# A change to a kernel

A Trainium2 kernel in raw Bass. Each change is traced through the code before it is run; then its result is given, and at the end why.

## The inputs

From the reference program:

~~~python
D_MODEL = 1024
BATCH = 1
SEQ = 256
DEPTH = 1
MLA_HEADS = 8
MLA_NOPE = 64
MLA_ROPE = 32
MLA_V = 64
MLA_QK = MLA_NOPE + MLA_ROPE
MLA_Q_RANK = 256
MLA_KV_RANK = 128
RET_HEADS = 4
RET_DK = 64
RET_DV = 128
CHUNK = 128
Q_BLOCK = 128
D_FF = 4 * D_MODEL
ROPE_BASE = 10000.0
EPS = 1e-5
MLA_WIDTH = MLA_HEADS * MLA_V
RET_WIDTH = RET_HEADS * RET_DV
MIX_WIDTH = MLA_WIDTH + RET_WIDTH
ALPHA = (2.0 * DEPTH) ** 0.25
BETA = (8.0 * DEPTH) ** -0.25
IN_SPLITS = (MLA_Q_RANK, MLA_KV_RANK, MLA_ROPE,
             RET_HEADS * RET_DK, RET_HEADS * RET_DK, RET_WIDTH, RET_WIDTH)
IN_WIDTH = sum(IN_SPLITS)
IN_OFFSETS = tuple(int(v) for v in np.cumsum(IN_SPLITS)[:-1])
N_META = 16
DN_HEADS = 4
DN_HEAD_DIM = 128
DN_WIDTH = DN_HEADS * DN_HEAD_DIM
DN_CONV = 4
DN_CHUNK = 64
SB_HEADS = 8
SB_HEAD_DIM = 64
SB_WIDTH = SB_HEADS * SB_HEAD_DIM
SB_BLOCK = 128
N_BRANCH = 2
IN_COLS = 4 * DN_WIDTH + 2 * DN_HEADS + 3 * SB_WIDTH + N_BRANCH * D_MODEL
COL_DN_V0 = 2 * DN_WIDTH
def setup_inputs(seed=0):
    out = dict(first_inputs(seed))
    for name, value in second_inputs(seed + 1).items():
        if name != "x":
            out[name + "_2"] = value
    return out
def setup_inputs(seed=0):
    import zlib
    import numpy as np
    out = dict(_drawn_inputs(seed))
    spreads = {}
    factors = {'b_ada': 5.507,
     'mla_q_norm': 8.0,
     'w_uq': 5.159,
     'mla_kv_norm': 8.0,
     'ret_gn_g': 8.0,
     'ret_gn_b': 33.669,
     'ln2_b': 2.765,
     'meta_tokens_2': 4.302,
     'b_gate_2': 8.0,
     'dn_a_log_2': 4.862,
     'dn_norm_g_2': 8.0,
     'ln1_b_2': 2.687,
     'router_group_b_2': 28.537,
     'router_expert_b_2': 32.023,
     'ln2_b_2': 2.852}
    for name, (base, spread) in spreads.items():
        noise = np.random.default_rng([zlib.crc32(name.encode()), seed]).standard_normal(out[name].shape)
        drawn = base * np.exp(spread * noise) if base else spread * noise
        out[name] = __import__('jax').numpy.asarray(drawn.astype(out[name].dtype))
    for name, factor in factors.items():
        out[name] = (out[name] * factor).astype(out[name].dtype)
    return out
~~~

## The kernel

This version passes the check below. Parts that the changes do not touch are left out, as marked.

~~~python
from collections import namedtuple
from contextlib import ExitStack
import numpy as np
import concourse.bass as bass
from concourse import mybir
ALU = mybir.AluOpType
ACT = mybir.ActivationFunctionType
AX = mybir.AxisListType.X
F32 = mybir.dt.float32
I32 = mybir.dt.int32
P = 128
DM = 1024
KD = DM // P
T = 2
NT = T * P
EPS = 1e-5
ALPHA = 2.0 ** 0.25
# ... lines 18 to 22 left out
RH, RDK, RDV = 4, 64, 128
# ... lines 24 to 27 left out
META = 16
# ... lines 29 to 43 left out
AT = chunk_plan()
FIXED = 6
BIG = 2
KNOWN = FIXED + 2
# ... lines 48 to 67 left out
FIXED_END = AT["experts"] + 3 * FIXED // 2 + KNOWN - FIXED
# ... lines 69 to 99 left out
def const_array():
# ... lines 101 to 109 left out
    lg = np.log(1.0 - 2.0 ** (-5.0 - np.arange(RH)))
    sc = RDK ** -0.5
# ... lines 112 to 144 left out
def build(nc, IN, out):
    ctx = ExitStack()
    with ctx:
# ... lines 148 to 161 left out
        S = namedtuple("Semaphores", names)(*[ctx.enter_context(nc.semaphore("s_" + n)) for n in names])
        landed = [S.landed0, S.landed1, S.landed2, S.landed3, S.landed4, S.landed5, S.landed6, S.landed7,
                  S.landed8, S.landed9, S.landed10]
        psum = ctx.enter_context(nc.psum_tensor("psum", [P, 8, 512], F32))
# ... lines 166 to 168 left out
        rowB = sb("rowB", [P, 2, 2, DM])
        gnB = sb("gnB", [P, 2, RH * RDV])
        X = sb("X", [P, T, DM])
        hT = sb("hT", [P, KD, L2])
# ... lines 173 to 182 left out
        def arena(off, *shape):
            n = int(np.prod(shape))
            assert off + n <= SCR, (off, n)
            a = scr[:, off:off + n]
            if len(shape) == 2:
                return a.rearrange("p (a b) -> p a b", b=shape[1])
            if len(shape) == 3:
                return a.rearrange("p (a b c) -> p a b c", b=shape[1], c=shape[2])
            return a
        stat = small[:, 0:24].rearrange("p (t n s) -> p t n s", t=2, s=6)
        mv = small[:, 24:28].rearrange("p (t s) -> p t s", s=2)
# ... lines 194 to 250 left out
        SK = scr[:, 16896:17664].rearrange("p (j n q) -> p j n q", j=2, n=3)
# ... lines 252 to 286 left out
        b_ = lambda n: psum[:, n, :]
# ... lines 288 to 295 left out
        def tr_count(i, t):
            return 2 * (i - 1) + t + 1
# ... lines 298 to 331 left out
        def group_wait(eng, g):
            if ends_chunk(g):
                eng.wait_ge(S.used, GROUPS[g][0] + 1)
            else:
                eng.wait_ge(S.g2_mm, EARLY + sum(not ends_chunk(n) for n in range(g + 1)))
        def tok(t):
            return slice(0, META) if t == 2 else slice(META + t * P, META + (t + 1) * P)
# ... lines 339 to 360 left out
        def zk_at(h):
            return psum[:, ZB[h % 4], 0:384]
        osT = arena(10276 + 5 * 1088, 4, NT)
# ... lines 364 to 369 stand in the diff
        side_before = EARLY - 1 + sum(not ends_chunk(g) for g in range(len(GROUPS)))
        def side_wait(eng, i):
            if i == 0:
                eng.wait_ge(S.g2_mm, EARLY)
            elif i % 4 == 3:
                eng.wait_ge(S.used, AT["dn_z"] + i // 4 + 1)
            else:
                eng.wait_ge(S.g2_mm, side_before + 3 * (i // 4) + i % 4 + 1)
        def pe_side(pe, mm, i, ks=range(KD)):
            n = AT["dn_z"] + i // 4
            if i % 4 == 0:
                landed_wait(pe, n)
            earlier = [j for j in range(i) if SIDE_BANK[j] == SIDE_BANK[i]]
            if earlier:
                pe.wait_ge(S.side_ev, earlier[-1] + 1)
            w = ring_at(n).rearrange("p (k n) -> p k n", k=KD)
            o = psum[:, SIDE_BANK[i], 0:NT]
            for k in ks:
                if i < 4:
                    last = mm(o, hT[:, k, tok(i // 2)], w[:, k, (i % 2) * NT:(i % 2 + 1) * NT],
# ... lines 390 to 393 left out
            if KD - 1 in ks:
                last.then_inc(S.used if i % 4 == 3 else S.g2_mm, 1)
        def act_side(act, i):
# ... lines 397 to 403 left out
            ins.then_inc(S.side_ev, 1)
        def pe_second(pe, mm, transposes, out_proj, raw_transposes, keep_warm):
            tr = nc.tensor.transpose
            landed_wait(pe, AT["sb_qkv"] + 2)
# ... lines 408 to 422 left out
            for g, (n, m, form) in enumerate(GROUPS):
                if g == 0 or ends_chunk(g - 1):
                    landed_wait(pe, n)
# ... lines 426 to 441 left out
                last.then_inc(S.used if ends_chunk(g) else S.g2_mm, 1)
# ... lines 443 to 467 left out
            for t, b in enumerate((3, 7, 4)):
                if t == 0:
                    pe.wait_ge(S.side_ev, 1)
# ... lines 471 to 476 left out
            pe.wait_ge(S.side_ev, 4)
# ... lines 478 to 484 left out
            pe.wait_ge(S.side_ev, 5)
# ... lines 486 to 514 left out
            pe.wait_ge(S.side_ev, 7)
# ... lines 516 to 521 left out
            pe.wait_ge(S.side_ev, 10)
# ... lines 523 to 535 left out
            pe.wait_ge(S.side_ev, 12)
# ... lines 537 to 640 left out
            pe.wait_ge(S.side_ev, 15)
# ... lines 642 to 670 left out
            pe.wait_ge(S.side_ev, 16)
# ... lines 672 to 690 left out
            def branch(i, m, o, src):
# ... lines 692 to 694 left out
                last.then_inc(S.br_mm if m < KD - 1 else S.used, 1)
            def delta_branch(m):
                if m == 0:
                    landed_wait(pe, AT["branch"])
                if m == 1:
                    pe.wait_ge(S.side_ev, N_SIDE)
# ... lines 701 to 713 left out
            pe.wait_ge(S.side_ev, 18)
# ... lines 715 to 735 left out
            landed_wait(pe, AT["branch"] + 1)
            for m in range(KD):
                branch(1, m, psum[:, ZB[m // 2], m % 2 * NT:(m % 2 + 1) * NT], osT)
            pe.wait_ge(S.rt_x, 2)
# ... lines 740 to 746 stand in the diff
            act.wait_ge(S.g2_mm, 1)
            sc.copy(sbv[:, 0, :], b_(6)).then_inc(S.g2_ev, 1)
            act_side(act, 0)
# ... lines 750 to 754 left out
            def evac(g):
                group_wait(act, g)
                b = psum[:, g % 4, :]
                if g < 12:
                    ins = sc.copy(raw[:, g, 3:3 + L2], b[:, 0:L2])
                elif g < 20:
                    ins = sc.activation(sbT[:, g - 12, :], b[:, 0:L2], ACT.Copy, scale=SD ** -0.5 if g < 16 else 1.0)
                elif g < 21:
                    ins = sc.copy(sbv[:, 1, :], b)
                else:
                    ins = sc.copy(sbvm[:, :, :].rearrange("p a d -> p (a d)"), b[:, 0:P])
                ins.then_inc(S.g2_ev, 1)
            def norm_roots(first):
                for i in range(first, first + 4):
# ... lines 769 to 807 left out
            sc.copy(M2[0:META, 1024:1088], psum[0:META, 5, 0:64]).then_inc(S.rd_a, 1)
# ... lines 809 to 818 left out
            sc.copy(x8(M6)[HIGH, :, HIGH], two(0)[HIGH, :, HIGH]).then_inc(S.rd_a, 1)
# ... lines 820 to 852 left out
            log_keep(1)
            act_side(act, 19)
            weights(1)
# ... lines 856 to 869 stand in the diff
            act_experts(act, link, ln_sqrt)
        def dve_second(dve, v, link, chain, residual, normalise, to_hT, proj_wait):
            for a in (ba, dN, kdN):
# ... lines 873 to 938 left out
            v.tensor_tensor(kdN[0:META, 2, :], psum[0:META, 6, META - 1:64:META], dN[0:META, 2, :],
                            ALU.subtract).then_inc(S.dnp, 1)
# ... lines 941 to 952 left out
            for t in range(3):
                r = slice(0, META) if t == 2 else slice(0, P)
                n = META if t == 2 else P
                src = psum[r, t, :].rearrange("p (h d) -> p h d", d=P)
# ... lines 957 to 986 left out
            for r, n in ((1, 3), (2, 6), (3, 8)):
# ... lines 988 to 990 left out
                if r == 2:
                    dve.wait_ge(S.side_ev, 4)
# ... lines 993 to 1070 left out
            def branch_wait(i, m):
                if m < KD - 1:
                    dve.wait_ge(S.br_mm, i * (KD - 1) + m + 1)
                else:
                    dve.wait_ge(S.used, AT["branch"] + i + 1)
            def delta_branch_out(m):
                branch_wait(0, m)
                v.tensor_tensor(mrg[:, m, :], psum[:, 7 if m % 2 == 0 else 3, 0:NT], gat[:, m, :], ALU.mult)\
# ... lines 1079 to 1087 left out
            dve.wait_ge(S.side_ev, 4 + KD)
# ... lines 1089 to 1093 left out
            z_evac(0)
            delta_branch_out(2)
            keep(1, 3)
            keep(1, 4)
# ... lines 1098 to 1108 stand in the diff
            last.then_inc(S.rt_x, 1)
            dve.wait_ge(S.side_ev, N_SIDE + 1)
            for q in range(4):
                branch_wait(1, 2 * q + 1)
                v.tensor_tensor(mtmp[:, q % 2], b_(ZB[q]).rearrange("p (a b) -> p a b", a=2),
                                gat[:, 8 + 2 * q:10 + 2 * q, :], ALU.mult).then_inc(S.mg, 1)
                dve.wait_ge(S.mg, KD + q + 1)
# ... lines 1116 to 1134 stand in the diff
            link(v.scalar_tensor_tensor(X[:, 1, :], X[:, 1, :], mv[:, 1, 0:1], rowB[:, 0, 0, :], ALU.subtract, ALU.mult))
            dve.wait_ge(S.ln_s, ln_count(5, 1))
            link(v.reciprocal(rstd[:, 1:2], sd[:, 1:2]))
            def shift_rows(half):
                f = slice(half * 512, (half + 1) * 512)
                return v.scalar_tensor_tensor(X[:, 1, f], X[:, 1, f], rstd[:, 1:2], rowB[:, 0, 1, f], ALU.mult, ALU.add)
            shift_rows(0).then_inc(S.xn, 1)
            dve_experts(dve, v, link, chain, shift_rows)
        def pool_tail(pool, link, affine, rows):
            pool.wait_ge(S.on, 1)
            pool.dma_start(Rw, IN["router_w"].rearrange("p (k n) -> p k n", k=KD)).then_inc(S.in_rt, 16)
            pool.dma_start(rb, IN["router_b"].partition_broadcast(P)).then_inc(S.in_rt, 16)
            pool.wait_ge(S.in_rt, 32)
            pool.wait_ge(S.zo, 2)
            nc.gpsimd.tensor_tensor(RwG, Rw, V("g3").unsqueeze(2).broadcast_to([P, KD, 36]), ALU.mult)
            nc.gpsimd.tensor_tensor(RwB, Rw, V("b3").unsqueeze(2).broadcast_to([P, KD, 36]), ALU.mult).then_inc(S.rt_x, 1)
            pool.wait_ge(S.mgd, 4)
            rows(4, 0, S.in_row0)
            pool.dma_start(gain_rows, IN["rows"][5].rearrange("a (b n) -> (a b) n", n=NT)).then_inc(S.in_row1, 16)
            pool.wait_ge(S.in_row0, 48)
            pool.wait_ge(S.xn_tr, tr_count(4, 0))
            link(nc.gpsimd.tensor_tensor(X[:, 0, :], X[:, 0, :], rowB[:, 0, 0, :], ALU.mult))
# ... lines 1157 to 1163 stand in the diff
            pool_experts(pool, link, affine)
        gain_rows = sm2[0:8, 128:128 + NT]
# ... lines 1166 to 1175 stand in the diff
            return arena(off, T, *shape)
        lg = rt(0, NG)
        every = arena(8, T * NG, EG)
        gmx, ohg, gex, gsum = rt(80, 1), rt(84, NG), rt(92, NG), rt(100, 1)
        oh1, oh2, both_oh = (arena(5504 + 64 * n, T * NG, EG) for n in range(3))
        m1, m2, tall = (arena(104 + 8 * n, T * NG, 1) for n in range(3))
# ... lines 1182 to 1220 left out
        yg = rowB[:, 0, 0, :]
# ... lines 1222 to 1224 left out
        first = arena(6688, T, P)
# ... lines 1226 to 1232 left out
        last_row = [arena(n, 512) for n in (0, 512, 1312, 5408)]
        extra_slot = [arena(6944 + CH * n, CH) for n in range(WHOLE - RING)]
        combB = arena(1824, 2, NT)
        eg_s = rowB[:, 0, 0, :].rearrange("p (a b) -> p a b", a=2)
# ... lines 1237 to 1259 stand in the diff
                last = mm(counts, C("ones"), mem[:, t, :], start=(t == 0), stop=(t == T - 1))
            last.then_inc(S.lg_mm, 1)
            mm(psum[:, 5, 0:NE], C("sbmul"), mem[:, 0, :], start=True, stop=True)
# ... lines 1263 to 1267 left out
            last.then_inc(S.lg_mm, 1)
            keep_warm(6, 2)
            def rank_products():
                pe.wait_ge(S.cmb, 3)
                mm(psum[0:1, 5, ORDER_AT:ORDER_AT + RANKED], C("num")[0:RANKED, 0:1], at_rank, start=True, stop=True)
                mm(psum[:, 5, RANKS_AT:RANKS_AT + RANKED], C("ones")[0:RANKED, :], rank_diag, start=True, stop=True)\
                    .then_inc(S.lg_mm, 1)
# ... lines 1275 to 1292 left out
        def pe_gathered(pe, mm, keep_warm, rank_products, last_gains):
# ... lines 1294 to 1304 left out
            def next_tokens():
# ... lines 1306 to 1308 left out
                last.then_inc(S.lg_mm, 1)
            def full_table():
# ... lines 1311 to 1313 left out
                last.then_inc(S.lg_mm, 1)
# ... lines 1315 to 1334 left out
            def gate_up(p):
                group = GROUPS_E[p]
                w = P // len(group)
                for e in group:
                    if GATE[e] != LAST_GATES[1]:
                        landed_wait(pe, GATE[e])
# ... lines 1341 to 1347 left out
                for k in range(KD):
                    if p == 0 and k == 4:
                        pe.wait_ge(S.xgv, 1)
                    if p == NP - 1 and k == KD // 2:
                        landed_wait(pe, LAST_GATES[1])
                    for i, e in enumerate(group):
                        last = mm(psum[i * w:(i + 1) * w, 2, :], xg[p % 2][:, k, i * w:(i + 1) * w],
                                  block_of(GATE[e], k), start=(k == 0), stop=(k == KD - 1))
                        if k == KD - 1:
                            last.then_inc(S.used, 1)
                    if p == 0 and k in (0, 1, 3, 5):
                        last.then_inc(S.lg_mm, 1)
# ... lines 1360 to 1389 left out
            def down(p, halves=(0, 1)):
                group = GROUPS_E[p]
                w = P // len(group)
                if p < NP - 1:
                    for e in group[::2]:
                        landed_wait(pe, DOWN[e])
# ... lines 1396 to 1398 left out
                for half in halves:
                    if p == NP - 1:
                        landed_wait(pe, DOWN[group[2 * half]])
                    for f in range(2):
                        for i, e in enumerate(group):
# ... lines 1404 to 1406 left out
                            if half == 1 and f == 1 and e % 2:
                                last.then_inc(S.used, 1)
# ... lines 1409 to 1430 left out
        def pe_dense(pe, mm):
# ... lines 1432 to 1435 left out
            last.then_inc(S.xn_tr, 1)
# ... lines 1437 to 1442 left out
            def down(s):
                e = TURNS[s]
                n = DOWN[e]
                landed_wait(pe, n)
                if e in GROUPS_E[-1]:
                    landed_wait(pe, n + 1 if e in GROUPS_E[-1][:2] else n - 1)
# ... lines 1449 to 1455 left out
                last.then_inc(S.used if e % 2 else S.d_mm, 1)
            def gate_up(s):
                e = TURNS[s]
                n = GATE[e]
                landed_wait(pe, n)
                if n == LAST_GATES[0]:
                    landed_wait(pe, LAST_GATES[1])
# ... lines 1463 to 1467 left out
                for i in range(2):
                    for f in range(2):
                        for k in range(KD):
# ... lines 1471 to 1473 left out
                            if s == 2 and i == f == k == 0:
                                last.then_inc(S.lg_mm, 5)
                last.then_inc(S.used, 1)
# ... lines 1477 to 1499 left out
        def gains_out(act, q):
            act.wait_ge(S.gains, q + 1)
            nc.scalar.copy(last_row[q], b_(3)).then_inc(S.gains_v, 1)
# ... lines 1503 to 1505 left out
        def act_gathered(act):
            def gathered(p):
                act.wait_ge(S.xg, p + 2 if p else 1)
                nc.scalar.copy(xg[p % 2][:, 0:4, :].rearrange("p k n -> p (k n)"), b_(0)).then_inc(S.xgv if p else S.eg, 1)
            gathered(0)
            for p in range(NP):
                act.wait_ge(S.used, GATE[GROUPS_E[p][-1]] + 1)
# ... lines 1513 to 1517 left out
                if p < NP - 1:
                    act.wait_ge(S.used, DOWN[GROUPS_E[p][-1]] + 1)
# ... lines 1520 to 1528 left out
        def act_dense(act):
            act.wait_ge(S.xn_tr, 10)
            nc.scalar.copy(hT[:, :, tok(1)], psum[:, 2:4, :].rearrange("p a (k n) -> p (a k) n", n=P)).then_inc(S.hT, 1)
            act.wait_ge(S.hrow, 32)
            for s, e in enumerate(TURNS):
# ... lines 1534 to 1536 left out
                nc.scalar.copy(combB[:, e % 2, :], psum[:, 2 * (e % 2), 0:NT]).then_inc(S.cB_ev, 1)
                act.wait_ge(S.used, GATE[e] + 1)
                nc.scalar.activation(eg_s[:, e % 2, :], b_(2 * (e % 2)), ACT.Silu).then_inc(S.eg, 1)
            for q in range(4):
                gains_out(act, q)
        def dve_experts(dve, v, link, chain, shift_rows):
# ... lines 1543 to 1550 stand in the diff
            link(v.scalar_tensor_tensor(by_tile[:, 1, :], raw_logits[:, NG:36], rstd[:, 1:2], shift[:, NG:36],
                                        ALU.mult, ALU.add))
            gl = lg[:, :, :]
            def group_choice():
                yield v.tensor_reduce(gmx, gl, AX, ALU.max)
                yield v.tensor_tensor(ohg, gl, gmx.broadcast_to([P, T, NG]), ALU.is_equal)
                yield v.tensor_tensor(ohg, ohg, C("tie", 0, NG).unsqueeze(1).broadcast_to([P, T, NG]), ALU.mult)
                yield v.tensor_reduce(tq, ohg, AX, ALU.max)
                yield v.tensor_tensor(ohg, ohg, tq.broadcast_to([P, T, NG]), ALU.is_equal)
                yield v.tensor_tensor(gex, gl, gmx.broadcast_to([P, T, NG]), ALU.subtract)
            def first_max(x, mx, oh, other):
# ... lines 1562 to 1564 left out
                link(v.tensor_tensor(oh, x, mx.broadcast_to([P, T * NG, EG]), ALU.is_equal))
                next(other, None)
                link(v.tensor_tensor(oh, oh, C("tie", 0, EG).unsqueeze(1).broadcast_to([P, T * NG, EG]), ALU.mult))
# ... lines 1568 to 1570 left out
                link(v.tensor_tensor(oh, oh, tall.broadcast_to([P, T * NG, EG]), ALU.is_equal))
# ... lines 1572 to 1580 left out
            v.tensor_tensor(mem[:, :, :].rearrange("p t (g e) -> p (t g) e", g=NG), both_oh,
                            in_group.broadcast_to([P, T * NG, EG]), ALU.mult).then_inc(S.cmb, 1)
# ... lines 1583 to 1599 left out
            dve.wait_ge(S.lg_mm, 4)
# ... lines 1601 to 1605 left out
            dve.wait_ge(S.lg_mm, 5)
# ... lines 1607 to 1640 left out
            dve.wait_ge(S.lg_mm, 6)
# ... lines 1642 to 1669 left out
            def mean_and_gain(t):
                link(half_stats(t, 1))
                v.bn_aggr(mv[:, t, :], stat[:, t, :, :].rearrange("p n s -> p (n s)")).then_inc(S.ln_v, 1)
                dve.wait_ge(S.ln_v, ln_count(6, t))
# ... lines 1674 to 1702 left out
        def dve_gathered(dve, v, choice_weights):
# ... lines 1704 to 1745 left out
            dve.wait_ge(S.lg_mm, 9)
# ... lines 1747 to 1755 left out
            def picks(p):
                shift = past[:, 12:16]
# ... lines 1758 to 1769 left out
            for p in range(NP):
# ... lines 1771 to 1777 left out
                if p >= 2:
                    dve.wait_ge(S.used, DOWN[GROUPS_E[p - 2][-1]] + 1)
                v.tensor_copy(turned[p % 2], psum[:, 3, 0:256]).then_inc(S.cTv, 1)
                if p == 0:
                    dve.wait_ge(S.lg_mm, 12)
# ... lines 1783 to 1788 left out
                dve.wait_ge(S.used, DOWN[GROUPS_E[p][-1]] + 1)
# ... lines 1790 to 1827 left out
        def pool_dense(pool):
            for s in range(NE):
                pool.wait_ge(S.eu, s + 1)
                pool.wait_ge(S.cB_ev, s + 1)
                if s >= 4:
                    if s % 2:
                        pool.wait_ge(S.used, DOWN[TURNS[s - 4]] + 1)
# ... lines 1835 to 1852 left out
        def ring_at(n):
            assert slots[n] < WHOLE
            return ring[:, slots[n], :] if slots[n] < RING else extra_slot[slots[n] - RING]
# ... lines 1856 to 1878 left out
        def landed_wait(eng, n):
            eng.wait_ge(landed[slots[n]], sum(16 * transfers(m) for m in range(n + 1) if slots[m] == slots[n]))
        @block.sync
        def _(sp):
            sp.dma_start(X[:, :, :], IN["x"].rearrange("(t p) d -> p t d", p=P)).then_inc(S.in_x, 16)
            sp.dma_start(C("ident"), IN["consts"][:, 0:P]).then_inc(S.in_cst, 16)
            sp.dma_start(crow, IN["c_row"]).then_inc(S.in_cst, 16)
            sp.dma_start(col[:, :], IN["cols"]).then_inc(S.in_col, 16)
# ... lines 1887 to 1891 left out
            def pieces():
                a, b = PIECED
                sp.wait_ge(S.perm, 1)
                first_gate, second_gate = expert(gate_of[a]), expert(gate_of[b])
                for i, (lo, hi) in enumerate(SLOT_PIECES):
                    if i < 4:
                        sp.wait_ge(S.lg_mm, (7, 8, 10, 11)[i])
                    else:
                        sp.wait_ge(S.used, AT["experts"] + 2)
# ... lines 1901 to 1903 left out
            def last_downs():
                numbers = [expert(e) for e in GROUPS_E[-1]]
                for half in range(2):
                    for e, number in zip(GROUPS_E[-1], numbers):
                        a = (e % 2) * (CH // 2) + half * (CH // 4)
                        sp.dma_start(ring_at(DOWN[e])[:, a:a + CH // 4],
                                     IN["downs"][bass.ds(number, 1), :, half * (CH // 4):(half + 1) * (CH // 4)])\
                            .then_inc(landed[slots[LAST_DOWN[half]]], 16)
            def last_gates():
                numbers = [expert(gate_of[n]) for n in LAST_GATES]
                for half in range(2):
                    f = slice(half * (CH // 2), (half + 1) * (CH // 2))
                    for n, number in zip(LAST_GATES, numbers):
                        sp.dma_start(ring_at(n)[:, f], IN["gates"][bass.ds(number, 1), :, f])\
                            .then_inc(landed[slots[LAST_GATES[half]]], 16)
            for n in LOADS:
# ... lines 1920 to 1923 left out
                if n == 2:
                    sp.dma_start(metaX, IN["meta"]).then_inc(S.in_meta, 16)
                earlier = [m for m in range(n) if slots[m] == slots[n]]
                if earlier:
                    sp.wait_ge(S.used, earlier[-1] + 1)
# ... lines 1929 to 1934 stand in the diff
                                sp.wait_ge(S.cmb, 1)
                            elif i == 2:
                                sp.wait_ge(S.affine, 4)
                                sp.wait_ge(S.afv, 1)
                            elif i == 3:
                                sp.wait_ge(S.perm, 1)
                        sp.dma_start(words, IN["stream"][n][:, a * 512:b * 512]).then_inc(landed[slots[n]], 16)
# ... lines 1942 to 1947 left out
                elif n in gate_of:
                    g = expert(gate_of[n])
                    for words, a, b in parts(n):
                        sp.dma_start(words, IN["gates"][bass.ds(g, 1), :, a * 512:b * 512]).then_inc(landed[slots[n]], 16)
# ... lines 1952 to 1964 left out
            for n in range(2 * T):
                t, f = n // 2, slice(n % 2 * 512, (n % 2 + 1) * 512)
                sp.wait_ge(S.xn, 10 + n + 1)
                sp.dma_start(out[t * P:(t + 1) * P, f], X[:, t, f]).then_inc(S.out_done, 16)
            sp.wait_ge(S.out_done, 16 * 2 * T)
        @block.gpsimd
        def _(pool):
            chain = [0]
            def link(ins):
                chain[0] += 1
                ins.then_inc(S.pool, 1)
                pool.wait_ge(S.pool, chain[0])
            def rows(i, buf, sem):
                pool.dma_start(rowB[:, buf, :, :], IN["rows"][i].partition_broadcast(P)).then_inc(sem, 16)
            pool.dma_start(posi[:, :], IN["pos"]).then_inc(S.in_pos, 16)
            landed_wait(pool, AT["head"])
            pool.dma_start(cst[:, P:], IN["consts"][:, P:]).then_inc(S.in_pos, 16)
            def affine(i, count):
                buf = i % 2
                pool.wait_ge((S.in_row0, S.in_row1)[buf], 16 * (i // 2 + 1))
                pool.wait_ge(S.xn_tr, tr_count(count, 1))
# ... lines 1986 to 1988 left out
                nc.gpsimd.tensor_tensor(X[:, :, :], X[:, :, :], b, ALU.add).then_inc(S.affine, 1)
            pool.wait_ge(S.used, 5)
# ... lines 1991 to 2024 left out
            pool.wait_ge(S.xn_tr, tr_count(2, 1))
            for n, op in enumerate((ALU.mult, ALU.add)):
                for m in range(KD):
                    f = slice(m * P, (m + 1) * P)
                    last = nc.gpsimd.tensor_tensor(X[:, :, f], X[:, :, f], rowB[:, 1, n:n + 1, f].broadcast_to([P, T, P]), op)
# ... lines 2030 to 2037 left out
        def _(pe):
# ... lines 2039 to 2043 left out
            def transposes(i, first=0, end=T):
                for t in range(first, end):
                    if i == 2 and t == 1:
                        ada(10)
                        pe.wait_ge(S.y_read, 1)
                        ada(11, 0, 5)
                    elif i not in (1, 4) and t == 1:
                        keep_warm(4, 3)
                    pe.wait_ge(S.xn, xn_count(i, t))
                    for k in range(KD):
# ... lines 2054 to 2078 stand in the diff
                last.then_inc(S.xn_tr, 1)
            def ada(c, first=0, end=KD):
                n = ada_chunk(c)
                if first == 0:
                    landed_wait(pe, n)
                w = ring_at(n).rearrange("p (k m q j) -> p k q m j", k=KD, m=4, q=4)
                for k in range(first, end):
# ... lines 2086 to 2089 left out
                if end == KD:
                    last.then_inc(S.used, 1)
# ... lines 2092 to 2097 left out
            def proj(k, c, t):
                a, b = PROJ[c]
                return mm(psum[:, 2 * c + t, 0:b - a], hT[:, k, tok(t)], ring_at(AT["head"] + k)[:, 2048 + a:2048 + b],
                          start=(k == 0), stop=(k == KD - 1))
            TAIL = 6
            for k in range(TAIL):
                landed_wait(pe, AT["head"] + k)
# ... lines 2105 to 2108 left out
                last.then_inc(S.used, 1)
            def proj_tail(c):
                for t in range(T):
                    for k in range(TAIL, KD):
                        if c == PROJ_ORDER[0] and t == 0:
                            landed_wait(pe, AT["head"] + k)
                        pe.wait_ge(S.hk, k + 1)
                        last = proj(k, c, t)
                        if c == PROJ_ORDER[-1] and t == 1:
                            last.then_inc(S.used, 1)
# ... lines 2119 to 2262 left out
            for half in range(2):
                landed_wait(pe, AT["w_out"] + half)
# ... lines 2265 to 2272 left out
            w_out(0, 0, b_(4)).then_inc(S.yh, 1)
            pe.wait_ge(S.mod_ev, 6)
            w_out(0, 1, b_(5)).then_inc(S.yh, 1)
            gate_rows(0, 16, 2)
            w_out(1, 0, b_(6)).then_inc(S.used, 1)
            w_out(1, 1, psum[:, 7, 0:256], slice(0, 256))
            transposes(2, 0, 1)
            w_out(1, 1, psum[:, 4, 0:256], slice(256, 512)).then_inc(S.used, 1)
            transposes(2, 1)
            ada(11, 5)
            def ff1(f):
                n = AT["ffn"]
                if f == 0:
                    landed_wait(pe, n)
# ... lines 2287 to 2295 left out
                last.then_inc(S.used if f == 3 else S.ff_mm, 1)
            def first_product(j, i, frees=False):
# ... lines 2298 to 2303 left out
                for k in range(4):
                    last = mm(psum[:, 0, at * P:(at + 1) * P], lhsT[:, k, :], rhs[:, k, :],
                              start=(k == 0), stop=(k == 3))
                    if k == 0 and frees:
                        last.then_inc(S.used, 1)
                return last
            def ff2(j, products):
                n = ff2_chunk(j // 2)
                landed_wait(pe, n)
# ... lines 2313 to 2316 left out
                S1, S2, S3, S4 = SK[:, j % 2, 0, :], SK[:, j % 2, 1, :], SK3[:, j % 8, :], SK[:, j % 2, 2, :]
                T1, T2, T3, T4 = TWK[j % 2][0], TWK[j % 2][1], TK[:, j % 8, 0, :], TK[:, j % 8, 1, :]
                for i in products:
# ... lines 2320 to 2323 left out
                    if j == FT // 2 - 1:
                        last.then_inc(S.yh, 1)
# ... lines 2326 to 2329 left out
            for j in range(FIRST, FT // 2):
# ... lines 2331 to 2333 left out
                landed_wait(pe, ff1_chunk(j // 2))
# ... lines 2335 to 2355 left out
                if j % 2:
                    last.then_inc(S.used, 1)
# ... lines 2358 to 2360 left out
            for i in (7, 4):
                for j in range(8, 16):
# ... lines 2363 to 2365 left out
                    if i == 7 and j == 8:
                        last.then_inc(S.used, 1)
            pe_second(pe, mm, transposes, out_proj, raw_transposes, keep_warm)
        @block.scalar
        def _(act):
            chain = [0]
            def link(ins):
                chain[0] += 1
                ins.then_inc(S.act, 1)
                act.wait_ge(S.act, chain[0])
            def ln_sqrt(i, t):
                act.wait_ge(S.ln_v, ln_count(i, t))
                nc.scalar.activation(sd[:, t:t + 1], mv[:, t, 1:2], ACT.Sqrt, bias=epsc).then_inc(S.ln_s, 1)
            def features(i, t, ks, A1, B1):
                act.wait_ge(S.xn_tr, tr_count(i, t))
# ... lines 2381 to 2394 left out
            for t in range(T):
                act.wait_ge(S.xn_tr, tr_count(1, t))
# ... lines 2397 to 2407 left out
            nc.scalar.activation(sd[0:META, 0:1], mv[0:META, 0, 1:2], ACT.Sqrt, bias=epsc[0:META]).then_inc(S.meta_s, 1)
# ... lines 2409 to 2414 left out
            nc.scalar.copy(rqk[:, 1, :], b_(3)).then_inc(S.pj_ev_a, 1)
            act.wait_ge(S.pj_mm, 4)
            nc.scalar.copy(pj[:, 1, :], psum[:, 1, 0:416]).then_inc(S.pj_ev_a, 1)
# ... lines 2418 to 2516 left out
        def _(dve):
            chain = [0]
            def link(ins):
                chain[0] += 1
                ins.then_inc(S.dve, 1)
                dve.wait_ge(S.dve, chain[0])
# ... lines 2523 to 2528 left out
            def normalise(i, t, rows=None):
                dve.wait_ge(S.ln_s, ln_count(i, t))
                link(v.reciprocal(rstd[:, t:t + 1], sd[:, t:t + 1]))
                if rows is None:
                    v.tensor_scalar(X[:, t, :], X[:, t, :], mv[:, t, 0:1], rstd[:, t:t + 1],
                                    ALU.subtract, ALU.mult).then_inc(S.xn, 1)
                else:
                    link(v.scalar_tensor_tensor(X[:, t, :], X[:, t, :], mv[:, t, 0:1], rows[:, 0, :],
                                                ALU.subtract, ALU.mult))
                    v.scalar_tensor_tensor(X[:, t, :], X[:, t, :], rstd[:, t:t + 1], rows[:, 1, :],
                                           ALU.mult, ALU.add).then_inc(S.xn, 1)
# ... lines 2540 to 2703 left out
            def residual(t, gate, y_wait, alpha=ALPHA):
                for half in range(2):
                    y_wait(t, half)
                    f = slice(half * 512, (half + 1) * 512)
                    y = b_(4 + 2 * t + half)
                    if gate is not None:
                        link(v.tensor_tensor(Sb2[:, t, f], y, gtB[:, gate, f], ALU.mult))
                        y = Sb2[:, t, f]
                    link(v.scalar_tensor_tensor(X[:, t, f], X[:, t, f], alpha, y, ALU.mult, ALU.add))
                    last = v.bn_stats(stat[:, t, half, :], X[:, t, f])
                link(last)
                v.bn_aggr(mv[:, t, :], stat[:, t, :, :].rearrange("p n s -> p (n s)")).then_inc(S.ln_v, 1)
            def proj_wait(name, count):
                def wait(t, half):
                    if t == 0:
                        dve.wait_ge(S.yh, count + half)
                    else:
                        dve.wait_ge(S.used, AT[name] + half + 1)
                return wait
# ... lines 2723 to 2774 left out
            def token_sums(j):
                dve.wait_ge(S.ff_sq, 2 * j + 2 if j < FIRST else 2 * FIRST + j - FIRST + 1)
                (a11, a21), (a12, a22) = [[fTr[:, (2 * j + k) % 16, h * P:(h + 1) * P] for h in range(2)] for k in range(2)]
                S1, S2, S3, S4 = SK[:, j % 2, 0, :], SK[:, j % 2, 1, :], SK3[:, j % 8, :], SK[:, j % 2, 2, :]
# ... lines 2779 to 2952 left out
~~~

## The check

Each version is built for the chip and then run in the instruction-level simulator with its race detector on. The run must end, and the outputs must be finite and agree with the reference within bounds. A version can fail by a data race, a semaphore race, a deadlock, NaN or inf, wrong values, a read of memory that it has not written, or a refusal by the build. The simulator fills memory that was never written with NaN and refuses most reads of bytes that still belong to an earlier tile.

## Change 1, to the kernel above

~~~diff
--- before.py
+++ after.py
@@ -364,6 +364,12 @@
         gat = rowB[:, :, :, :].rearrange("p a b d -> p (a b d)").rearrange("p (g n) -> p g n", n=NT)
         mrg = arena(0, 8, NT)
         mtmp = arena(12452, 2, 2, NT)
+        TA, TB = arena(2048, 4, 512), arena(4096, 4, 512)
+        S1, S2, S3, S4 = (hT[:, 4 * (n % 2):4 * (n % 2) + 4, META + P * (n // 2):META + P * (n // 2 + 1)] for n in range(4))
+        OUT_BANK = {1: 4, 2: 0, 6: 2, 5: 6, 3: 1, 7: 4, 4: 7}
+        upper = rowB[:, 1, 0, 0:512]
+        def w_half(half):
+            return ring_at(AT["w_out2"] + half).rearrange("p (k n) -> p k n", k=KD)
         SIDE_BANK = [7, 2, 0, 1, 5, 6, 3, 7, 6, 7, 6, 7, 6, 7, 6, 7, 3, 7, 3, 3]
         N_SIDE = 4 + 2 * KD
         RAW_FROM = 16
@@ -740,7 +746,7 @@
             pe.wait_ge(S.mg, KD)
             mm(psum[:, 3, 0:72], C("ones"), router_sums.rearrange("p a n -> p (a n)"), start=True, stop=True)\
                 .then_inc(S.lg_mm, 1)
-            out_proj("w_out2", mrg, 5, S.mgd)
+            out_proj()
             pe_experts(pe, mm, raw_transposes, keep_warm)
         def act_second(act, link, ln_sqrt, act_hT):
             sc = nc.scalar
@@ -856,14 +862,16 @@
             act.wait_ge(S.side_ev, N_SIDE)
             late = gat[:, RAW_FROM - 4:2 * KD, :]
             sc.activation(late, late, ACT.Sigmoid).then_inc(S.side_ev, 1)
+            act.wait_ge(S.mgd, 6)
+            sc.copy(upper, b_(OUT_BANK[1])).then_inc(S.side_ev, 1)
             ln_sqrt(5, 0)
             act.wait_ge(S.xn_tr, tr_count(4, 0))
             for k in range(KD):
                 last = sc.activation(hT[:, k, tok(0)], psum[:, k // 4, (k % 4) * P:(k % 4 + 1) * P],
                                      ACT.Identity, bias=V("b3", k, k + 1), scale=V("g3", k, k + 1))
             last.then_inc(S.hT0, 1)
-            for half in range(2):
-                act.wait_ge(S.xn_tr, tr_count(4, 1) + half)
+            for half in (1, 0):
+                act.wait_ge(S.xn_tr, tr_count(4, 1) + 1 - half)
                 sc.copy(hT[:, 4 * half:4 * half + 4, tok(1)], b_(2 + half).rearrange("p (k n) -> p k n", n=P))\
                     .then_inc(S.hT, 1)
             ln_sqrt(5, 1)
@@ -1098,11 +1106,20 @@
             delta_branch_out(3)
             for j in range(4):
                 mask(1, j)
+            for half in range(2):
+                landed_wait(dve, AT["w_out2"] + half)
+            w0, w1 = w_half(0), w_half(1)
+            def first_sum(j):
+                return v.tensor_tensor(TA[:, j, :], w1[:, 2 * j, :], w0[:, 2 * j, :], ALU.subtract)
             delta_branch_out(4)
+            first_sum(0)
             delta_branch_out(5)
+            first_sum(1)
             delta_branch_out(6)
+            first_sum(2)
             z_evac(1)
             delta_branch_out(7)
+            link(first_sum(3))
             dve.wait_ge(S.rt_x, 1)
             for n, rows in enumerate((RwG, RwB)):
                 last = v.tensor_reduce(router_sums[:, n, :], rows.rearrange("p k n -> p n k"), AX, ALU.add)
@@ -1116,19 +1133,65 @@
                 v.tensor_tensor(mrg[:, 2 * q:2 * q + 2, :], mrg[:, 2 * q:2 * q + 2, :], mtmp[:, q % 2],
                                 ALU.add).then_inc(S.mgd, 1)
             dve.wait_ge(S.affine, 3)
-            residual(0, None, proj_wait("w_out2", 10))
-            normalise(5, 0)
+            dve.wait_ge(S.mgd, 4)
+            even, odd = mrg[:, 0::2, :], mrg[:, 1::2, :]
+            link(v.tensor_tensor(S1, even[:, :, P:NT], odd[:, :, P:NT], ALU.add))
+            link(v.tensor_tensor(S2, S1, even[:, :, 0:P], ALU.subtract))
+            def second_sum(j):
+                v.tensor_tensor(TB[:, j, :], w1[:, 2 * j + 1, :], TA[:, j, :], ALU.subtract).then_inc(S.mgd, 1)
+            def with_product(t, half, n, alpha=1.0):
+                f = slice(half * 512, (half + 1) * 512)
+                return v.scalar_tensor_tensor(X[:, t, f], X[:, t, f], alpha, b_(OUT_BANK[n]), ALU.mult, ALU.add)
+            def with_upper(t, half, alpha=ALPHA):
+                f = slice(half * 512, (half + 1) * 512)
+                return v.scalar_tensor_tensor(X[:, t, f], X[:, t, f], alpha, upper, ALU.mult, ALU.add)
+            def statistics(t, half):
+                return v.bn_stats(stat[:, t, half, :], X[:, t, half * 512:(half + 1) * 512])
+            def spread_of(t):
+                v.bn_aggr(mv[:, t, :], stat[:, t, :, :].rearrange("p n s -> p (n s)")).then_inc(S.ln_v, 1)
+            second_sum(0)
+            dve.wait_ge(S.yh, 10)
+            with_product(0, 0, 1, ALPHA).then_inc(S.mgd, 1)
+            for j in range(1, 4):
+                second_sum(j)
+            v.tensor_tensor(S4, odd[:, :, 0:P], S2, ALU.subtract).then_inc(S.mgd, 1)
+            v.tensor_tensor(S3, even[:, :, 0:P], even[:, :, P:NT], ALU.subtract).then_inc(S.mgd, 1)
             dve.wait_ge(S.lg_mm, 1)
             v.tensor_scalar(less_mean, psum[:, 3, 0:36], -1.0, None, ALU.mult)
-            link(v.tensor_tensor(shift, psum[:, 3, 36:72], rb, ALU.add))
-            for half in range(2):
-                f = slice(half * 512, (half + 1) * 512)
-                dve.wait_ge(S.used, AT["w_out2"] + half + 1)
-                v.scalar_tensor_tensor(X[:, 1, f], X[:, 1, f], ALPHA, b_(6 + half), ALU.mult, ALU.add).then_inc(S.y_read, 1)
-                dve.wait_ge(S.y_read, half + 2)
-                last = v.bn_stats(stat[:, 1, half, :], X[:, 1, f])
-            link(last)
-            v.bn_aggr(mv[:, 1, :], stat[:, 1, :, :].rearrange("p n s -> p (n s)")).then_inc(S.ln_v, 1)
+            v.tensor_tensor(shift, psum[:, 3, 36:72], rb, ALU.add)
+            dve.wait_ge(S.mgd, 11)
+            dve.wait_ge(S.yh, 11)
+            link(with_product(0, 0, 2))
+            statistics(0, 0)
+            dve.wait_ge(S.yh, 12)
+            dve.wait_ge(S.side_ev, N_SIDE + 2)
+            v.tensor_tensor(upper, upper, b_(OUT_BANK[6]), ALU.add).then_inc(S.mgd, 1)
+            for j in range(4):
+                last = v.tensor_tensor(TB[:, j, :], w0[:, 2 * j + 1, :], TB[:, j, :], ALU.subtract)
+            last.then_inc(S.mgd, 1)
+            dve.wait_ge(S.yh, 13)
+            for j in range(4):
+                v.tensor_tensor(TA[:, j, :], w1[:, 2 * j + 1, :], w1[:, 2 * j, :], ALU.subtract).then_inc(S.mgd, 1)
+            dve.wait_ge(S.mgd, 17)
+            link(with_upper(0, 1))
+            link(with_product(0, 1, 5))
+            dve.wait_ge(S.yh, 14)
+            link(with_product(0, 1, 3))
+            link(statistics(0, 1))
+            spread_of(0)
+            with_product(1, 1, 5, ALPHA)
+            normalise(5, 0)
+            dve.wait_ge(S.yh, 15)
+            link(v.tensor_tensor(upper, upper, b_(OUT_BANK[7]), ALU.add))
+            with_upper(1, 1, 1.0).then_inc(S.y_read, 1)
+            with_upper(1, 0)
+            dve.wait_ge(S.y_read, 2)
+            link(statistics(1, 1))
+            dve.wait_ge(S.yh, 16)
+            with_product(1, 0, 4).then_inc(S.y_read, 1)
+            dve.wait_ge(S.y_read, 3)
+            link(statistics(1, 0))
+            spread_of(1)
             dve.wait_ge(S.ln_v, ln_count(5, 1))
             dve.wait_ge(S.in_row0, 48)
             dve.wait_ge(S.xn_tr, tr_count(4, 1) + 1)
@@ -1157,7 +1220,7 @@
             nc.gpsimd.tensor_tensor(X[:, 0, :], X[:, 0, :], rowB[:, 0, 1, :], ALU.add).then_inc(S.affine, 1)
             pool.wait_ge(S.affine, 4)
             pool.dma_start(hrows[0:P], X[:, 0, :]).then_inc(S.hrow, 16)
-            pool.wait_ge(S.used, AT["w_out2"] + 2)
+            pool.wait_ge(S.lg_mm, 3)
             link(nc.gpsimd.memset(xr[0], 0.0))
             pool.wait_ge(S.afv, 1)
             pool.dma_start(hrows[P:NT], X[:, 1, :]).then_inc(S.hrow, 16)
@@ -1166,10 +1229,10 @@
         lay = gnB[:, :, :].rearrange("p a b -> p (a b)")
         Rw = lay[:, 0:288].rearrange("p (k n) -> p k n", k=KD)
         rb = lay[:, 288:324]
-        RwG, RwB = (arena(4896 + 288 * n, KD, 36) for n in range(2))
-        router_sums = arena(5480, 2, 36)
-        less_mean, shift = arena(5700, 36), arena(5736, 36)
-        raw_logits = arena(5780, 36)
+        RwG, RwB = (arena(6180 + 288 * n, KD, 36) for n in range(2))
+        router_sums = arena(6756, 2, 36)
+        less_mean, shift = arena(6828, 36), arena(6864, 36)
+        raw_logits = arena(6900, 36)
         alpha_i = sm2[:, 0:128]
         NG, EG = 4, NE // 4
         def rt(off, *shape):
@@ -1237,23 +1300,23 @@
         eh_s = eg_s
         hid = arena(4896, 4, 512)
         def pe_experts(pe, mm, raw_transposes, keep_warm):
-            def logits(t, ks):
+            def logits(t, ks, first, final):
                 for k in ks:
                     if t == 0:
-                        last = mm(psum[:, 5, 0:36], hT[:, k, tok(0)], Rw[:, k, :], start=(k == 0), stop=(k == KD - 1))
+                        last = mm(psum[:, 1, 0:36], hT[:, k, tok(0)], Rw[:, k, :], start=(k == first), stop=(k == final))
                     else:
-                        last = mm(psum[:, 4, 0:36], hT[:, k, tok(1)], RwG[:, k, :], start=(k == 0), stop=(k == KD - 1))
-                if KD - 1 in ks:
+                        last = mm(psum[:, 4, 0:36], hT[:, k, tok(1)], RwG[:, k, :], start=(k == first), stop=(k == final))
+                if final in ks:
                     last.then_inc(S.lg_mm, 1)
             pe.wait_ge(S.in_rt, 32)
             pe.wait_ge(S.hT0, 3)
-            logits(0, range(4))
-            raw_transposes(1)
-            logits(0, range(4, KD))
+            logits(0, range(4), 0, 7)
+            raw_transposes(0)
+            logits(0, range(4, KD), 0, 7)
             pe.wait_ge(S.hT, 5)
-            logits(1, range(4))
+            logits(1, range(4, KD), 4, 3)
             pe.wait_ge(S.hT, 6)
-            logits(1, range(4, KD))
+            logits(1, range(4), 4, 3)
             keep_warm(6, 5)
             pe.wait_ge(S.cmb, 1)
             for t in range(T):
@@ -1543,8 +1606,8 @@
             dve.wait_ge(S.lg_mm, 2)
             dve.wait_ge(S.in_rt, 32)
             by_tile = every.rearrange("p (t g) e -> p t (g e)", t=T)
-            v.tensor_tensor(lg[:, 0, :], psum[:, 5, 0:NG], rb[:, 0:NG], ALU.add)
-            v.tensor_tensor(by_tile[:, 0, :], psum[:, 5, NG:36], rb[:, NG:36], ALU.add)
+            v.tensor_tensor(lg[:, 0, :], psum[:, 1, 0:NG], rb[:, 0:NG], ALU.add)
+            v.tensor_tensor(by_tile[:, 0, :], psum[:, 1, NG:36], rb[:, NG:36], ALU.add)
             dve.wait_ge(S.lg_mm, 3)
             link(v.scalar_tensor_tensor(raw_logits, less_mean, mv[:, 1, 0:1], psum[:, 4, 0:36], ALU.mult, ALU.add))
             v.scalar_tensor_tensor(lg[:, 1, :], raw_logits[:, 0:NG], rstd[:, 1:2], shift[:, 0:NG], ALU.mult, ALU.add)
@@ -1929,6 +1992,8 @@
                 if n == AT["experts"] + RING - 1:
                     sp.wait_ge(S.mgd, 4)
                 if n < FIXED_END:
+                    if n == FIXED_END - 2:
+                        sp.wait_ge(S.y_read, 3)
                     for i, (words, a, b) in enumerate(parts(n)):
                         if n == FIXED_END - 1:
                             if i == 1:
@@ -2054,25 +2119,31 @@
                         last = nc.tensor.transpose(psum[:, 2 * t + k // 4, (k % 4) * P:(k % 4 + 1) * P],
                                                    X[:, t, k * P:(k + 1) * P], C("ident"))
                     last.then_inc(S.xn_tr, 1)
-            def out_proj(name, src, norm, pairs):
+            def out_product(n, left, right, ready=None):
+                for j in range(4):
+                    if ready:
+                        pe.wait_ge(S.mgd, ready[j])
+                    last = mm(b_(OUT_BANK[n]), left(j), right(j), start=(j == 0), stop=(j == 3))
+                    if (n, j) in ((7, 0), (4, 0)):
+                        last.then_inc(S.used, 1)
+                    if n == 4 and j == 0:
+                        transposes(5, 0, 1)
+                    if n == 4 and j == 2:
+                        raw_transposes(1)
+                last.then_inc(S.yh, 1)
+            def out_proj():
                 for half in range(2):
-                    landed_wait(pe, AT[name] + half)
-                for t in range(T):
-                    for half in range(2):
-                        last_one = t == 1 and half == 1
-                        if last_one:
-                            transposes(norm, 0, 1)
-                        w = ring_at(AT[name] + half).rearrange("p (k n) -> p k n", k=KD)
-                        for k in range(KD):
-                            if t == 0 and half == 0 and k % 2 == 0:
-                                pe.wait_ge(pairs, k // 2 + 1)
-                            if last_one and k == 4:
-                                raw_transposes(0)
-                            last = mm(b_(4 + 2 * t + half), src[:, k, t * P:(t + 1) * P], w[:, k, :],
-                                      start=(k == 0), stop=(k == KD - 1))
-                        last.then_inc(S.yh if t == 0 else S.used, 1)
+                    landed_wait(pe, AT["w_out2"] + half)
+                w0, w1 = w_half(0), w_half(1)
+                out_product(1, lambda j: mrg[:, 2 * j, 0:P], lambda j: w0[:, 2 * j, :], (1, 2, 3, 4))
+                out_product(2, lambda j: mrg[:, 2 * j + 1, 0:P], lambda j: w0[:, 2 * j + 1, :])
+                out_product(6, lambda j: S2[:, j, :], lambda j: TB[:, j, :], (5, 7, 8, 9))
+                out_product(5, lambda j: S1[:, j, :], lambda j: TA[:, j, :])
+                out_product(3, lambda j: S4[:, j, :], lambda j: w1[:, 2 * j + 1, :], (10, 10, 10, 10))
+                out_product(7, lambda j: S3[:, j, :], lambda j: TA[:, j, :], (14, 15, 16, 17))
+                out_product(4, lambda j: mrg[:, 2 * j + 1, P:NT], lambda j: TB[:, j, :])
             def raw_transposes(half):
-                pe.wait_ge(S.y_read, half + 2)
+                pe.wait_ge(S.y_read, 3 - half)
                 for k in range(4 * half, 4 * half + 4):
                     last = nc.tensor.transpose(psum[:, 2 + half, (k % 4) * P:(k % 4 + 1) * P],
                                                X[:, 1, k * P:(k + 1) * P], C("ident"))
~~~

### Trace

1. Inventory of the diff.
   - Names: `TA` at arena 2048..4096, `TB` at 4096..6144; S1..S4 in `hT` token columns; `OUT_BANK`; `upper` = `rowB[:,1,0,0:512]`; `w_half`.
   - PE: `out_proj()` makes seven products. `raw_transposes` waits `y_read` 3-half. Logits of tile 0 move from bank 5 to bank 1, and tile 1 takes k 4..7 first.
   - ACT: copies bank 4 to `upper` after `mgd` 6, increments `side_ev`, and evacuates halves in order 1, 0.
   - DVE: weight sums, token sums, combinations, statistics; reads bank 1 for logits.
   - Pool: the memset waits `lg_mm` 3 in place of `used`. `RwG` and its neighbours move to 6180..6936.
   - SP: waits `y_read` 3 at `FIXED_END - 2`.

2. Is the algebra right? Let A11 and A12 be even and odd k of tokens 0, A21 and A22 those of tokens 1, with w0 and w1 as column halves. S1=A21+A22, S2=S1-A11, S4=A12-S2, S3=A11-A21. `TA`=B12-B11=T1, `TB`=B22-T1=T2, later `TB`=B21-T2=-T4 and `TA`=B22-B12=T3. Row 0 half 0 gets P1+P2. Half 1 gets `upper`(P1+P6)+P5+P3. Row 1 half 1 gets P5 + (P1+P6+P7). Row 1 half 0 gets the same `upper` + A22·(-T4). These are the four Winograd results. ALPHA enters each quarter of X once: `with_product(0,0,1,ALPHA)`, `with_upper(0,1)`, `with_product(1,1,5,ALPHA)` and `with_upper(1,0)`; the rest use 1.0.

3. `mgd` by count. The q loop gives 1..4, `second_sum(0)` 5, the first X update 6, `second_sum(1..3)` 7, 8, 9, S4 10, S3 11, the `upper` add 12, the last -T4 slice 13, and the T3 slices 14..17. PE waits (1,2,3,4), (5,7,8,9), 10 and (14..17). Each matches its operand. P5 needs T1 and S1: `link(first_sum(3))` and the link on S1 precede count 5. P4 needs -T4: count 13 lies below 17, which P7 waited for.

4. `yh` by count. The old wait was 10 for the first product, so P1=10, P2=11, P6=12, P5=13, P3=14, P7=15, P4=16. DVE waits 10 before reading bank 4, 11 before bank 0, 12 before bank 2, 13 before bank 6, 14 before bank 1, 15 before the second use of bank 4, and 16 before bank 7. All agree.

5. Are sums overwritten under a reader? `TB` becomes -T4 after `yh` 12, when P6 is complete. `TA` becomes T3 after `yh` 13, when P5 is complete. DVE reads T1 in `second_sum` before that, and `dve.wait_ge(S.mgd, 11)` passed. Both are ordered.

6. Bank 4 holds P1 and then P7. Can P7 land while ACT still copies P1? P7 waits `mgd` 14. Count 12 is behind `dve.wait_ge(S.side_ev, N_SIDE + 2)`, so the ACT copy is done, and DVE's own read is count 6. ACT starts only after `mgd` 6, so ACT and DVE do not meet in the bank either. The Trainium skill (PSUM page) makes even two simultaneous reads an error; here they are separated.

7. Other banks. P1 enters bank 4 after `mgd` 1, as the removed code did. P2, P6, P5, P3 and P4 start after `mgd` 4, when every branch result in `ZB` has been read. `transposes(5, 0, 1)` inside P4 writes banks 0 and 1. It waits for `xn`, issued after P2 and P3 were read. P4's open group is in bank 7, so the transposes clear no bits there. `raw_transposes(1)` writes bank 3, whose router sums DVE read before `y_read` 2. `raw_transposes(0)` writes bank 2 after `y_read` 3, and P6 was read long before. Bank 6 for `keep_warm(6, 5)`: both reads of P5 precede `y_read` 2. Logits in bank 1 follow `hT0` 3, so ACT has finished reading that bank. Logits in bank 4 follow `hT` 5, and P7 was read before `y_read` 2.

8. `y_read` base: PE waited 1 earlier. `with_upper(1,1,1.0)` makes 2 and `with_product(1,0,4)` makes 3. Raw half 1 waits 2 and half 0 waits 3. `xn_tr`: tile 0 gives 7, raw half 1 gives 8, raw half 0 gives 9. ACT waits 8 for half 1 and 9 for half 0. `hT` 5 then covers k 4..7, read first with start at k=4 and stop at k=3. DVE waits 9 before changing X tile 1.

9. Does the cycle P4 → transposes → DVE → ACT close? PE at P4 j=0 needs `xn`. DVE's `normalise(5,0)` needs `ln_s`, ACT needs `ln_v` from `spread_of(0)`, and that needs no `yh` count past 14. PE at j=2 needs `y_read` 2, which needs `yh` 15, already given. `yh` 16 comes after both. No cycle.

10. `hT` as scratch: S1 is k 0..3 and S2 k 4..7 in token block 0; S3 and S4 are in block 1, ending at column 272 = L2. The last earlier readers are the side products, finished since DVE waited `side_ev` N_SIDE+1. ACT rewrites block 0 after `xn_tr` 7, past P6 and P5, and block 1 after 8, past P3 and P7. DVE's read of S2 for S4 is count 10.

11. `upper` lies at flat 2048..2560 of rowB, which is `gat` 8 and 9, read at q=0. ACT writes it after `mgd` 6. Pool's `rows(4, 0, ...)` fills only rowB[:,0]. No overlap.

12. Same-engine DVE hazards, where the skill's VectorE page says the DRAIN does not make a read after write safe. S1 to S2 is linked. X(0,0) is covered by wait 11. `TB` in place: counts 5..9 lie under wait 11. `upper` is covered by wait 17, X(0,1) is linked at each step, and `with_product(1,1,5)` precedes the links in `normalise`. `with_upper(1,0)` precedes `link(statistics(1,1))`. The final X(1,0) is under `y_read` 3. `bn_aggr` follows linked statistics for both tiles.

13. Weight slots. `used` for w0 fires at P7 j=0, after count 14, so DVE's last w0 read (13) is done. For w1 it fires at P4 j=0, after count 17 and P3. Both are sound. SP's loads for the slots therefore cannot pass a reader, and the early DVE wait on `landed` cannot be overtaken by a later fill.

14. DVE now waits for both w_out2 chunks before `delta_branch_out(4)`. Could their loads need branch chunks freed by later DVE work? Only if the ring were three slots or fewer, branch being two chunks before. Side chunks are all used by m=1 (`side_ev` N_SIDE). RING is in a left-out line; a cycle is not shown.

15. Arena space. `TB` ends at 6144, `RwG`/`RwB` take 6180..6756, sums to 6828, less_mean to 6864, shift to 6900, raw_logits to 6936, and `extra_slot` starts at 6944. The scratch stays disjoint from the early loads. `first` at 6688..6944 overlaps, but its writers are left out; so are `xr`, the delta operand addresses and the occupants of 2048..4096 when `first_sum(0)` writes. Pool's wait on `lg_mm` 3 (router 1, logits 2 and 3) puts the memset after P4 and the `RwG` reads and needs nothing that Pool issues later. SP at `FIXED_END - 2` waits `y_read` 3, reached without that load.

16. Forecast. The printed lines leave no failure: algebra, counts, banks and slot release agree. The riskiest visible access is P7 into bank 4 over P1, closed by the `side_ev` N_SIDE+2 wait ahead of `mgd` 14. What remains is `TA` written early and the moved router scratch, over bytes whose former users are not printed; a fault there would most likely be a race. A pass is expected.

Verdict before the run: it passes the check (chance of passing: 77 in 100).

### Result

The version passed the check. It also gave the right result on a Trainium2 chip.

## Why change 1 passed

A near version failed with a data race:

~~~text
PsumBankConflict: PSUM bank conflict (core 0): Activation READ(psum) and the earlier DVE READ(psum) both use PSUM bank 4, partitions 0-31, and nothing orders them: the earlier instruction is DVE instruction #791 and engine Activation is only synchronized with DVE instructions through #787.
[cut]
~~~

From that version to this one:

~~~diff
--- before.py
+++ after.py
@@ -863,6 +863,5 @@
             late = gat[:, RAW_FROM - 4:2 * KD, :]
             sc.activation(late, late, ACT.Sigmoid).then_inc(S.side_ev, 1)
-            act.wait_ge(S.mgd, 4)
-            act.wait_ge(S.yh, 10)
+            act.wait_ge(S.mgd, 6)
             sc.copy(upper, b_(OUT_BANK[1])).then_inc(S.side_ev, 1)
             ln_sqrt(5, 0)
@@ -2126,5 +2125,5 @@
                         pe.wait_ge(S.mgd, ready[j])
                     last = mm(b_(OUT_BANK[n]), left(j), right(j), start=(j == 0), stop=(j == 3))
-                    if n == 7 and j < 2:
+                    if (n, j) in ((7, 0), (4, 0)):
                         last.then_inc(S.used, 1)
                     if n == 4 and j == 0:
~~~

The forced place is bank 4. Product 1 lands there and has two readers: DVE's `with_product(0, 0, 1, ALPHA)` and ACT's `sc.copy(upper, b_(OUT_BANK[1]))`. What separates them is `act.wait_ge(S.mgd, 6)`. Counts 1 to 4 come from the merge loop, 5 from `second_sum(0)`, and 6 from that DVE read itself. DVE issued the read after `dve.wait_ge(S.yh, 10)`, so count 6 also proves that product 1 is finished; the separate `yh` wait can go.

The near version had `act.wait_ge(S.mgd, 4)` and `act.wait_ge(S.yh, 10)`. DVE waited for the same `yh` 10, so both engines were released into bank 4 together. The message says this: Activation and DVE reads, bank 4, ordered only through #787. Likely #787 carries `mgd` 4 and #791 is the `with_product` read.

The deciding rule stands in the message and in the Trainium skill's PSUM page: two engines must not access one bank and quadrant at once, two reads included. That page measured ScalarE-read with VectorE-read as an error on trn2, with readers mostly getting wrong data; the near version on a chip is not run.

The other reuse, product 7 over product 1, holds because its first wait is `mgd` 14, behind DVE's `side_ev` N_SIDE + 2 wait.

The trace in hindsight. The forecast was right. Step 6 decided it: it placed DVE's bank 4 read at count 6 and ACT's copy behind it, which is what the near version lacked. Recounted: `mgd` reaches 17, `yh` runs 10 to 16, `y_read` reaches 3, `xn_tr` goes 7, 8, 9, and the router scratch ends at 6936. 

Step 14 rested on RING, which is left out, and step 15 on unseen users of the early `TA` bytes and of the moved router scratch. For this build the pass settles in the simulator, on the paths that this run executed, that the early `landed` wait does not deadlock and that those bytes do not race. Step 16 called product 7 over product 1 the riskiest visible access and put the remaining risk on those bytes; the neighbouring failure came from the two readers of product 1 in bank 4.

To carry over. When a change gives one PSUM bank and quadrant a second reader on another engine, check that the later reader is ordered after the earlier read, for example by a wait for a count raised by that read itself; a shared wait on the producer orders each after the write and neither after the other.
